# A change to a kernel

A Trainium2 kernel in Tile. Each change is traced through the code before it is run; then its result is given, and at the end why.

## The inputs

From the reference program:

~~~python
D_MODEL = 1024
BATCH = 1
SEQ = 1024
DEPTH = 1
CHUNK = 64
SGU_CHUNK = 128
SGU_WIDTH = D_MODEL // 2
SGU_GROUPS = 4
SGU_GROUP_DIM = SGU_WIDTH // SGU_GROUPS
MLSTM_WIDTH = D_MODEL // 2
MLSTM_HEADS = 4
MLSTM_V_DIM = MLSTM_WIDTH // MLSTM_HEADS
MLSTM_QK_DIM = MLSTM_V_DIM // 2
QK_TOTAL = MLSTM_HEADS * MLSTM_QK_DIM
CONV_WIDTH = 4
MIX_WIDTH = SGU_WIDTH + MLSTM_WIDTH
IN_WIDTH = 2 * SGU_WIDTH + 2 * QK_TOTAL + 2 * MLSTM_WIDTH + 2 * MLSTM_HEADS
D_FF = ((8 * D_MODEL // 3 + 127) // 128) * 128
EPS = 1e-6
kernel_name = "hybrid_sgu_mlstm_macaron_block"
_drawn_inputs = setup_inputs
def setup_inputs(seed: int = 0) -> dict:
    key = jax.random.key(seed)
    ks = jax.random.split(key, 24)
    def nrm(k, shape, scale):
        return jax.random.normal(k, shape, jnp.float32) * scale
    return {
        "x": nrm(ks[0], (BATCH, SEQ, D_MODEL), 1.0),
        "ffn1_norm": 1.0 + nrm(ks[1], (DEPTH, D_MODEL), 0.02),
        "ffn1_w_gate": nrm(ks[2], (DEPTH, D_MODEL, D_FF), D_MODEL ** -0.5),
        "ffn1_w_up": nrm(ks[3], (DEPTH, D_MODEL, D_FF), D_MODEL ** -0.5),
        "ffn1_w_down": nrm(ks[4], (DEPTH, D_FF, D_MODEL), D_FF ** -0.5),
        "mix_norm": 1.0 + nrm(ks[5], (DEPTH, D_MODEL), 0.02),
        "w_in": nrm(ks[6], (DEPTH, D_MODEL, IN_WIDTH), D_MODEL ** -0.5),
        "sgu_ln_g": 1.0 + nrm(ks[7], (DEPTH, SGU_WIDTH), 0.02),
        "sgu_ln_b": nrm(ks[8], (DEPTH, SGU_WIDTH), 0.02),
        "sgu_w": nrm(ks[9], (DEPTH, SGU_GROUPS, SGU_CHUNK, SGU_CHUNK), SGU_CHUNK ** -0.5),
        "sgu_b": 1.0 + nrm(ks[10], (DEPTH, SGU_GROUPS, SGU_CHUNK), 0.1),
        "conv_w": nrm(ks[11], (DEPTH, CONV_WIDTH, 2 * QK_TOTAL), CONV_WIDTH ** -0.5),
        "conv_b": nrm(ks[12], (DEPTH, 2 * QK_TOTAL), 0.02),
        "igate_b": nrm(ks[13], (DEPTH, MLSTM_HEADS), 0.1),
        "fgate_b": jnp.linspace(3.0, 6.0, MLSTM_HEADS, dtype=jnp.float32)[None, :]
                    + nrm(ks[14], (DEPTH, MLSTM_HEADS), 0.1),
        "mh_norm": 1.0 + nrm(ks[15], (DEPTH, MLSTM_WIDTH), 0.02),
        "w_out": nrm(ks[16], (DEPTH, MIX_WIDTH, D_MODEL), MIX_WIDTH ** -0.5),
        "ffn2_norm": 1.0 + nrm(ks[17], (DEPTH, D_MODEL), 0.02),
        "ffn2_w_gate": nrm(ks[18], (DEPTH, D_MODEL, D_FF), D_MODEL ** -0.5),
        "ffn2_w_up": nrm(ks[19], (DEPTH, D_MODEL, D_FF), D_MODEL ** -0.5),
        "ffn2_w_down": nrm(ks[20], (DEPTH, D_FF, D_MODEL), D_FF ** -0.5),
        "final_norm": 1.0 + nrm(ks[21], (D_MODEL,), 0.02),
    }
def setup_inputs(seed=0):
    import zlib
    import numpy as np
    out = dict(_drawn_inputs(seed))
    spreads = {}
    factors = {'ffn1_norm': 5.295,
     'mix_norm': 3.153,
     'sgu_ln_g': 89.904,
     'sgu_ln_b': 94.918,
     'conv_b': 37.14,
     'igate_b': 200.0,
     'mh_norm': 200.0,
     'ffn2_norm': 36.043,
     'final_norm': 20.845,
     'sgu_b': 14.236}
    for name, (base, spread) in spreads.items():
        noise = np.random.default_rng([zlib.crc32(name.encode()), seed]).standard_normal(out[name].shape)
        drawn = base * np.exp(spread * noise) if base else spread * noise
        out[name] = __import__('jax').numpy.asarray(drawn.astype(out[name].dtype))
    for name, factor in factors.items():
        out[name] = (out[name] * factor).astype(out[name].dtype)
    return out
~~~

## The kernel

This version passes the check below.

~~~python
from contextlib import ExitStack
import numpy as np
import concourse.bacc as bacc
import concourse.bass as bass
import concourse.tile as tile
from concourse import bass_utils, mybir
from concourse.masks import make_identity
F32 = mybir.dt.float32
F32R = mybir.dt.float32r
AF = mybir.ActivationFunctionType
ALU = mybir.AluOpType
PSUM = bass.MemoryType.PSUM
DRAM = bass.MemoryType.DRAM
P = 128
D = 1024
S = 1024
T = 512
NCH = S // T
KT = D // P
FF = 2816
NF = FF // P
NP = NF // 2
EPS = 1e-6
LNEXP = "natural_log_exp_and_others"
TABLES = {
    AF.Ln: LNEXP,
    AF.Exp: LNEXP,
    AF.Sqrt: "sqrt_and_others",
    AF.Silu: "silu_and_others",
    AF.Sigmoid: "sigmoid_and_others",
    AF.Gelu_apprx_tanh: "gelu_apprx_tanh_and_others",
}
NOSYNC = mybir.DependencyInfo(mybir.DependencyClass.NoSync, mybir.DependencyReason.DATA)
C_W = 32
C_B = 48
M_H = 52
G_B = 56
A_OF = {1: "A11", 2: "A12", 3: "S4", 4: "A22", 5: "S1", 6: "S2", 7: "S3"}
UNITS = ("A11", "A12", "A22", "S1", "S2", "S3", "S4")
GROUPS = ((0, 4), (4, 8), (8, 11))
STAGES = (5, 5, 7, 10, 12)
class Net:
    def __init__(self, ctx, tc, d):
        self.tc, self.nc, self.d = tc, tc.nc, d
        nc = self.nc
        def pool(name, bufs, **kw):
            return ctx.enter_context(tc.tile_pool(name=name, bufs=bufs, **kw))
        self.cp = pool("const", 1)
        self.big = pool("big", 14)
        self.xt = pool("xt", 17)
        self.st = pool("st", 3)
        self.pad = pool("pad", 1)
        self.dp = pool("dram", 1, space=DRAM)
        self.ones = self.cp.tile([P, P], F32R, name="ones")
        one = self.tmp("one", P)
        nc.vector.memset(one, 1.0)
        nc.vector.tensor_copy(self.ones, one)
        self.eps = self.cp.tile([P, 1], F32, name="eps")
        nc.vector.memset(self.eps, EPS)
        self.cols = self.cp.tile([P, d["cols"].shape[1]], F32, name="cols")
        nc.scalar.dma_start(self.cols, d["cols"])
        self.pad.tile([P, 48], F32, name="pad")
        self.ident = self.cp.tile([P, P], F32, name="ident")
        make_identity(nc, self.ident)
        self.mask = self.cp.tile([P, P], F32, name="mask")
        nc.gpsimd.memset(self.mask, 0.0)
        nc.gpsimd.affine_select(
            out=self.mask, in_=self.mask, compare_op=ALU.is_ge, fill=-1e30, base=0, pattern=[[1, P]], channel_multiplier=-1
        )
        self.loaded = None
        self.last_table = None
        self.turn = 0
        self.x = [[None] * KT for _ in range(NCH)]
    def ffn_pools(self, ctx):
        tc = self.tc
        self.rp = ctx.enter_context(tc.tile_pool(name="raw", bufs=5, reuse_waits="tile"))
        self.up = ctx.enter_context(tc.tile_pool(name="unit", bufs=4, reuse_waits="tile"))
        self.ps = ctx.enter_context(tc.tile_pool(name="ps", bufs=8, space=PSUM, reuse_waits="tile"))
    def mix_pools(self, ctx):
        tc = self.tc
        def pool(name, bufs, **kw):
            return ctx.enter_context(tc.tile_pool(name=name, bufs=bufs, reuse_waits="tile", **kw))
        self.rp = pool("mraw", 2)
        self.wp = pool("mw", 8)
        self.mp = pool("mix", 2)
        self.psg = pool("psg", 2, space=PSUM)
        self.psm = pool("psm", 3, space=PSUM)
        self.pss = pool("pss", 1, space=PSUM)
        self.wq = []
        self.wready = {}
        self.wcast, self.wsub = {}, {}
        self.wnext = 0
    def tmp(self, name, n=T):
        return self.xt.tile([P, T + 16], F32, tag="t", name=name)[:, 0:n]
    def after(self, ins, other):
        self.tc.add_manual_dep(ins.ins, other, NOSYNC, reason="not before its place")
    def table(self, out, in_, func, **kw):
        nc, tc = self.nc, self.tc
        name = TABLES[func]
        chain = []
        if name != self.loaded:
            self.loaded = name
            if name == LNEXP:
                chain.append(nc.scalar.preload_act_table_set(name))
        chain.append(nc.scalar.activation(out, in_, func, **kw))
        for ins in chain:
            if self.last_table is not None:
                tc.add_manual_dep(ins.ins, self.last_table, NOSYNC, reason="one table at a time")
            self.last_table = ins.ins.name
    def mm3(self, out, terms, start=True, stop=True):
        nc = self.nc
        n = len(terms)
        for i, (wh, wl, hh, hl) in enumerate(terms):
            nc.tensor.matmul(out, wh, hh, start=start and i == 0, stop=False, skip_group_check=True)
            nc.tensor.matmul(out, wh, hl, start=False, stop=False, skip_group_check=True)
            ins = nc.tensor.matmul(out, wl, hh, start=False, stop=stop and i == n - 1, skip_group_check=True)
        return ins
    def square(self, x, acc, pst, after=None):
        nc = self.nc
        if acc is None:
            acc = self.st.tile([P, T], F32, tag="s", name="acc")
            nc.scalar.activation(acc, x, AF.Square)
        else:
            sq = pst("sq")
            ins = nc.scalar.activation(sq, x, AF.Square)
            if after is not None:
                self.after(ins, after)
            nc.vector.tensor_add(acc, sq, acc)
        return acc
    def rstd(self, acc, hl, pst, pin=True):
        return self.rsqrt(self.total(self.hi_lo(acc, hl), pst, pin))
    def hi_lo(self, acc, hl):
        nc = self.nc
        hi, lo = hl[:, 0], hl[:, 1]
        nc.scalar.copy(hi, acc)
        nc.vector.tensor_sub(lo, acc, hi.bitcast(F32))
        return hi, lo
    def total(self, parts, pst, pin=True):
        nc = self.nc
        ps = pst("stat")
        for i, a in enumerate(parts):
            ins = nc.tensor.matmul(ps, self.ones, a, start=i == 0, stop=i == 1)
            if i == 0 and pin:
                self.tc.keep_in_program_order(ins)
        return ps
    def squares(self, c):
        nc = self.nc
        ps = self.fpsum("stat")
        for k in range(KT):
            if k % 4 == 0:
                sq = self.big.tile([P, 4, T], F32, tag="b", name="sq")
            nc.scalar.activation(sq[:, k % 4], self.x[c][k], AF.Square)
            if k % 2:
                pair = sq[:, k % 4 - 1]
                nc.vector.tensor_add(pair, pair, sq[:, k % 4])
                nc.tensor.matmul(ps, self.ones.bitcast(F32), pair, start=k == 1, stop=k == KT - 1)
        return ps
    def rsqrt(self, ps):
        nc = self.nc
        r = self.st.tile([P, T], F32, tag="s", name="rstd")
        q = self.st.tile([P, T], F32, tag="s", name="rsq")
        self.table(r, ps, AF.Ln, bias=self.eps, scale=1.0 / D)
        self.table(r, r, AF.Exp, scale=-0.5)
        nc.vector.tensor_mul(q, r, r)
        nc.vector.scalar_tensor_tensor(q, ps, D * EPS, q, op0=ALU.add, op1=ALU.mult)
        nc.vector.tensor_scalar(q, q, -0.5 / D, 1.5, op0=ALU.mult, op1=ALU.add)
        nc.vector.tensor_mul(r, r, q)
        return r
    def fpsum(self, name):
        return self.ps.tile([P, T], F32, tag="ps", name=name)
    def unit(self, name, tag=None):
        self.turn += 1
        return self.up.tile([P, 2, T], F32R, tag=tag or "uw"[self.turn % 2], name=name)
    def split(self, hi, lo, src, eng=None, after=None):
        nc = self.nc
        cast = nc.scalar.copy(hi, src)
        if after is not None:
            self.after(cast, after)
        (eng or nc.vector).tensor_sub(lo, src, hi.bitcast(F32))
        return cast.ins.name
    def load_x(self, src, k0=0, k1=KT, after=None):
        for c in range(NCH):
            for k in range(KT):
                t = self.tmp(f"x{c}{k}")
                ins = self.nc.sync.dma_start(t, src[c, :, k])
                if after is not None:
                    self.after(ins, after)
                self.x[c][k] = t
    def h_units(self, gcol, r):
        nc = self.nc
        self.h = {
            u: tuple(self.big.tile([P, 4, T], F32R, tag="b", name=f"{u}{s}") for s in ("h", "l")) for u in UNITS
        }
        def put(u, k, src, eng=None):
            self.split(self.h[u][0][:, k], self.h[u][1][:, k], src, eng)
        def norm(c, k):
            x = self.x[c][k]
            g = self.cols[:, gcol + k : gcol + k + 1]
            nc.vector.scalar_tensor_tensor(x, x, g, r[c], op0=ALU.mult, op1=ALU.mult)
            return x
        def first():
            for j, u in enumerate(("A11", "A12")):
                for k in range(4):
                    put(u, k, norm(0, 4 * j + k))
        def quads():
            x = self.x
            return [(x[0][k], x[0][4 + k], x[1][k], x[1][4 + k]) for k in range(4)]
        def s1():
            for k, (a11, a12, a21, a22) in enumerate(quads()):
                norm(1, k)
                norm(1, 4 + k)
                nc.vector.tensor_add(a21, a21, a22)
                put("S1", k, a21)
        def s2():
            for k, (a11, a12, a21, a22) in enumerate(quads()):
                nc.vector.tensor_sub(a21, a21, a11)
                put("S2", k, a21)
        def s4():
            for k, (a11, a12, a21, a22) in enumerate(quads()):
                nc.vector.tensor_sub(a12, a12, a21)
                put("S4", k, a12)
        def s3():
            for k, (a11, a12, a21, a22) in enumerate(quads()):
                nc.vector.tensor_sub(a21, a22, a21)
                put("S3", k, a21)
        def a22():
            for k, q in enumerate(quads()):
                put("A22", k, q[3])
        return first, (s1, s2, s4, s3, a22)
    def gate_up(self, n):
        nc, d = self.nc, self.d
        self.actd = {
            (u, g): self.dp.tile([q1 - q0, P, T], F32, name=f"act{n}{u}{g}")
            for u in UNITS
            for g, (q0, q1) in enumerate(GROUPS)
        }
        blocks = [(p, m) for p in range(NP) for m in ("g", "u")]
        rows, sil, fence, extra = {}, {}, {}, []
        early = 3
        def row(b, i):
            p, m = blocks[b]
            if (b, i) not in rows:
                if b == early - 1:
                    if not extra:
                        extra.append(self.big.tile([P, 4, T], F32, tag="b", name=f"r{m}"))
                    rows[b, i] = extra[0][:, 2 * i : 2 * i + 2]
                else:
                    rows[b, i] = self.rp.tile([P, 2, T], F32, tag="r", name=f"r{m}{i}")
                nc.sync.dma_start(rows[b, i].rearrange("p a t -> p (a t)"), d[f"{m}{n}"][2 * p + i])
            return rows[b, i]
        def weight(b, M):
            r0 = row(b, 0)
            if M in (1, 2):
                src = r0[:, M - 1]
            else:
                r1 = row(b, 1)
                if M == 5:
                    src = r1[:, 0]
                    nc.vector.tensor_sub(src, r1[:, 0], r0[:, 0])
                elif M == 6:
                    src = r1[:, 0]
                    nc.vector.tensor_sub(src, r1[:, 1], r1[:, 0])
                elif M == 7:
                    src = r0[:, 0]
                    nc.vector.tensor_sub(src, r1[:, 0], r0[:, 0])
                elif M == 4:
                    src = r0[:, 1]
                    nc.vector.tensor_sub(src, r0[:, 1], r1[:, 0])
                else:
                    src = r1[:, 1]
            w = self.unit("wu")
            name = self.split(w[:, 0], w[:, 1], src, after=fence.get("early"))
            if (b, M) == (early - 1, 2):
                fence["early"] = name
            return w
        bank, part = {}, {}
        place = {1: "X", 6: "X", 7: "X", 4: "X", 5: "Z", 3: "Z", 2: "W"}
        def product(b, M, w):
            ch = place[M]
            new = M in (1, 2, 5)
            if new:
                bank[b, ch] = self.fpsum("p" + ch)
            ps = bank[b, ch]
            hh, hl = self.h[A_OF[M]]
            ins = self.mm3(
                ps, [(w[:, 0, k * P : k * P + P], w[:, 1, k * P : k * P + P], hh[:, k], hl[:, k]) for k in range(4)], start=new
            )
            self.last_mm = ins.ins.name
            if (b, M) == (len(blocks) - 1, 1):
                self.gate = self.last_mm
        def evac(b, M):
            p, m = blocks[b]
            ps = bank[b, place[M]]
            key = {1: "m1", 5: "m5", 6: "u2"}.get(M)
            if key:
                part[b, key] = self.tmp(key)
                nc.scalar.copy(part[b, key], ps)
                return
            if M == 4:
                if m == "g":
                    s = self.tmp("s21")
                    self.table(s, ps, AF.Silu)
                    sil[p, "A21"] = s
                else:
                    s = sil[p, "A21"]
                    nc.vector.tensor_mul(s, ps, s)
                    finish(p)
                return
            key, name = {2: ("m1", "A11"), 3: ("u2", "A12"), 7: ("m5", "A22")}[M]
            t = part.pop((b, key))
            nc.vector.tensor_add(t, ps, t)
            if m == "g":
                self.table(t, t, AF.Silu)
                sil[p, name] = t
            else:
                s = sil[p, name]
                nc.vector.tensor_mul(s, t, s)
                store(p, name, s)
        def store(p, u, t):
            g = next(i for i, (q0, q1) in enumerate(GROUPS) if q0 <= p < q1)
            nc.sync.dma_start(self.actd[u, g][p - GROUPS[g][0]], t)
        def finish(p):
            a11, a12, a21, a22 = (sil.pop((p, q)) for q in ("A11", "A12", "A21", "A22"))
            s1 = a21
            nc.vector.tensor_add(s1, a21, a22)
            store(p, "S1", s1)
            s2, s3, s4 = (self.tmp(q) for q in ("S2", "S3", "S4"))
            nc.vector.tensor_sub(s2, s1, a11)
            store(p, "S2", s2)
            nc.vector.tensor_sub(s3, a22, s2)
            store(p, "S3", s3)
            nc.vector.tensor_sub(s4, a12, s2)
            store(p, "S4", s4)
        steps = [(b, M) for M in (1, 2) for b in range(early)]
        steps += [(b, M) for M in (5, 6, 3, 7, 4) for b in range(early)][:-1]
        for b in range(early, len(blocks)):
            steps += [(b, 1), (b - 1, 4)] + [(b, M) for M in (2, 5, 6, 3, 7)]
        steps.append((len(blocks) - 1, 4))
        return steps, weight, product, evac
    def run(self, steps, weight, product, evac, ahead, hold=0, stages=(), at=(), early=()):
        held = []
        ready = {}
        n = len(steps)
        for what, lead in early:
            for i in range(min(lead, n)):
                what(*steps[i])
        for i in range(min(ahead, n)):
            ready[i] = weight(*steps[i])
        for i, (b, M) in enumerate(steps):
            for what, lead in early:
                if i + lead < n:
                    what(*steps[i + lead])
            product(b, M, ready.pop(i))
            if i < hold:
                held.append((b, M))
            else:
                evac(b, M)
            if i + ahead < len(steps):
                ready[i + ahead] = weight(*steps[i + ahead])
            for when, what in stages:
                if when == i:
                    what()
            if i == hold:
                for step in held:
                    evac(*step)
            for when, what in at:
                if when == (b, M):
                    what()
    def down(self, n, xsrc, hook, order, early=None):
        nc, d = self.nc, self.d
        gate = self.gate
        quad, strm, bank = {}, {}, {}
        def part(p, i, j):
            if p not in quad:
                quad[p] = (self.big.tile([P, 4, T], F32, tag="b", name="wq"), set())
            t, have = quad[p]
            q = 2 * i + j
            if q not in have:
                have.add(q)
                ins = nc.sync.dma_start(t[:, q], d[f"d{n}"][2 * p + i, :, j * T : j * T + T])
                self.after(ins, gate)
            return t[:, q]
        def stream(M, p):
            u = A_OF[M]
            g = next(i for i, (q0, q1) in enumerate(GROUPS) if q0 <= p < q1)
            q0, q1 = GROUPS[g]
            if (u, g) not in strm:
                strm[u, g] = self.big.tile([P, 4, T], F32, tag="b", name="as")
            t = strm[u, g][:, p - q0]
            if (u, "p", p) not in strm:
                strm[u, "p", p] = t
                ins = nc.sync.dma_start(t, self.actd[u, g][p - q0])
                self.after(ins, gate)
            return t
        source = {1: (0, 0), 2: (1, 0), 5: (0, 1), 6: (0, 1), 7: (0, 0), 4: (1, 0), 3: (1, 1)}
        def fetch(M, p):
            stream(M, p)
            part(p, *source[M])
            if M == 6:
                part(p, 1, 1)
        def diff(M, p):
            src = part(p, *source[M])
            if M == 5:
                nc.vector.tensor_sub(src, src, part(p, 0, 0))
            elif M == 6:
                nc.vector.tensor_sub(src, part(p, 1, 1), src)
            elif M == 7:
                nc.vector.tensor_sub(src, part(p, 0, 1), src)
            elif M == 4:
                nc.vector.tensor_sub(src, src, part(p, 0, 1))
        def units(M, p):
            a = self.unit("au", "u")
            self.split(a[:, 0], a[:, 1], stream(M, p))
            w = self.unit("wu", "w")
            self.split(w[:, 0], w[:, 1], part(p, *source[M]))
            return a, w
        place = {1: "X", 6: "X", 7: "X", 4: "X", 5: "Z", 3: "Z", 2: "W"}
        adds = {1: (0, 0), 2: (0, 0), 5: (1, 4), 6: (0, 4), 3: (0, 4), 7: (1, 4), 4: (1, 0)}
        left = {(c, k): 0 for c in range(NCH) for k in range(KT)}
        for M in order:
            c, k0 = adds[M]
            for j in range(4):
                left[c, k0 + j] += 1
        def product(M, p, aw):
            a, w = aw
            ch = place[M]
            new = p == 0 and M in (1, 2, 5)
            for j in range(4):
                if new:
                    bank[ch, j] = self.fpsum("p" + ch)
                s = slice(j * P, j * P + P)
                ins = self.mm3(bank[ch, j], [(w[:, 0, s], w[:, 1, s], a[:, 0], a[:, 1])], start=new, stop=p == NP - 1)
            self.last_mm = ins.ins.name
        def evac(M, p):
            if p < NP - 1:
                return
            c, k0 = adds[M]
            self.evacs = []
            for j in range(4):
                x = self.x[c][k0 + j]
                ins = nc.vector.scalar_tensor_tensor(x, bank[place[M], j], 0.5, x, op0=ALU.mult, op1=ALU.add)
                self.evacs.append(ins)
                left[c, k0 + j] -= 1
                if left[c, k0 + j] == 0:
                    hook(c, k0 + j)
        steps = [(M, p) for M in order for p in range(NP)]
        hooks = [((order[0], 3), lambda: self.load_x(xsrc, after=self.last_mm))]
        if early:
            hooks.append(early)
        self.run(steps, units, product, evac, ahead=3, at=hooks, early=((fetch, 8), (diff, 5)))
    def plan(self, key, src):
        self.wq.append((key, src))
    def prepare(self, upto):
        nc = self.nc
        while self.wnext < min(upto, len(self.wq)):
            key, src = self.wq[self.wnext]
            self.wnext += 1
            raw = self.rp.tile([P, 1024], F32, tag="mr", name="raw")
            nc.sync.dma_start(raw, src)
            hi = self.wp.tile([P, 1024], F32R, tag="w", name="whi")
            if key == "gates":
                h3, r3 = (t.rearrange("p (k m) -> p k m", m=P) for t in (hi, raw))
                nc.scalar.copy(h3[:, :, 0:64], r3[:, :, 0:64])
                nc.vector.tensor_sub(h3[:, :, 64:P], r3[:, :, 64:P], h3[:, :, 0:64].bitcast(F32))
                self.wready[key] = hi
                continue
            lo = self.wp.tile([P, 1024], F32R, tag="w", name="wlo")
            cast = nc.scalar.copy(hi, raw)
            self.wcast[key] = cast.ins.name
            self.wsub[key] = nc.vector.tensor_sub(lo, raw, hi.bitcast(F32)).ins.name
            self.wready[key] = (hi, lo)
    def weight(self, key, ahead):
        at = next(i for i, (k, _) in enumerate(self.wq) if k == key)
        self.prepare(at + 1 + ahead)
        return self.wready[key]
    def norm(self, c, gcol, r, after=None):
        nc = self.nc
        hi = [self.big.tile([P, 4, T], F32R, tag="b", name=f"hh{c}{j}") for j in range(2)]
        lo = [self.big.tile([P, 4, T], F32R, tag="b", name=f"hl{c}{j}") for j in range(2)]
        for k in range(KT):
            h = self.tmp("hn")
            g = self.cols[:, gcol + k : gcol + k + 1]
            nc.vector.scalar_tensor_tensor(h, self.x[c][k], g, r, op0=ALU.mult, op1=ALU.mult)
            a, b = hi[k // 4][:, k % 4], lo[k // 4][:, k % 4]
            cast = nc.scalar.copy(a, h)
            if after is not None:
                self.after(cast, after)
            nc.vector.tensor_sub(b, h, a.bitcast(F32))
        return [(hi[k // 4][:, k % 4], lo[k // 4][:, k % 4]) for k in range(KT)]
    def plan_mix(self):
        d = self.d
        for key in ("qk0", "qk1", "gates", "qk2", "qk3"):
            self.plan(key, d["wg"] if key == "gates" else d["wqk"][int(key[2])])
        for key, n in (("u", 4), ("v", 4), ("o", 4), ("r", 4), ("w", 8)):
            for i in range(n):
                self.plan(f"{key}{i}", d["w" + key][i])
    def block(self, key, c, h, middle=None):
        wh, wl = self.weight(key, 2)
        self.turn += 1
        if key[0] in "uq" and self.turn % 2:
            ps = self.psm.tile([P, T], F32, tag="po", name="pb")
        else:
            ps = self.psg.tile([P, T], F32, tag="pg", name="pg")
        terms = [(wh[:, k * P : k * P + P], wl[:, k * P : k * P + P], *h[c][k]) for k in range(KT)]
        self.mm3(ps, terms[:4], stop=False)
        if middle:
            middle()
        ins = self.mm3(ps, terms[4:], start=False)
        self.log.append(ins.ins.name)
        return ps
    def tokens(self, key, n, h):
        nc = self.nc
        w = [self.weight(f"{key}{i}", 1) for i in range(4)]
        ps = self.psg.tile([P, T], F32, tag="pg", name="pt")
        c, t0 = n // 4, (n % 4) * P
        for k in range(KT):
            wh, wl = (a[:, (k % 2) * T : (k % 2) * T + T] for a in w[k // 2])
            hh, hl = (a[:, t0 : t0 + P] for a in h[c][k])
            nc.tensor.matmul(ps, hh, wh, start=k == 0, stop=False)
            nc.tensor.matmul(ps, hh, wl, start=False, stop=False)
            nc.tensor.matmul(ps, hl, wh, start=False, stop=k == KT - 1)
        return ps
    def rows(self, name):
        return self.big.tile([P, 4, T], F32, tag="b", name=name).rearrange("p (b a) t -> p b (a t)", b=2)
    def gate_rows(self):
        nc = self.nc
        t = self.rows("Rf")
        self.R, self.f = t[:, 0], t[0:4, 1]
        nc.gpsimd.memset(self.R[0:64], 0.0)
    def gate_block(self, c, h):
        nc = self.nc
        gb = self.cols[:, G_B : G_B + 2]
        w = self.weight("gates", 2)
        ps = self.psg.tile([P, T], F32, tag="pg", name="pgate")
        for k in range(KT):
            wk = w[:, k * P : k * P + P]
            nc.tensor.matmul(ps, wk, h[c][k][0], start=k == 0, stop=False)
            nc.tensor.matmul(ps, wk, h[c][k][1], start=False, stop=k == KT - 1)
        cs = slice(c * T, c * T + T)
        def evac():
            for j, row in ((0, self.R[0:4, cs]), (1, self.f[:, cs])):
                nc.vector.tensor_scalar_add(row, ps[32 * j : 32 * j + 4], gb[0:4, j : j + 1])
                nc.vector.tensor_add(row, row, ps[64 + 32 * j : 68 + 32 * j])
        return evac
    def gate_math(self):
        nc = self.nc
        R, f = self.R, self.f
        ig = R[0:4]
        ew, lk = self.rows("ew"), self.rows("lk")
        e, w, l, keep = ew[0:4, 0], ew[0:4, 1], lk[0:4, 0], lk[0:4, 1]
        nc.gpsimd.memset(keep, 1.0)
        nc.gpsimd.memset(keep.rearrange("p (n t) -> p n t", t=P)[:, :, 0:1], 0.0)
        nc.scalar.activation(e, f, AF.Abs)
        self.table(e, e, AF.Exp, scale=-1.0)
        nc.vector.tensor_scalar_add(w, e, 1.0)
        self.table(l, w, AF.Ln)
        nc.vector.scalar_tensor_tensor(e, w, -1.0, e, op0=ALU.add, op1=ALU.subtract)
        self.table(w, l, AF.Exp, scale=-1.0)
        nc.vector.tensor_mul(e, e, w)
        nc.vector.tensor_sub(l, l, e)
        nc.vector.scalar_tensor_tensor(f, f, 0.0, l, op0=ALU.min, op1=ALU.subtract)
        b, m = e, w
        nc.vector.tensor_tensor_scan(b, keep, f, 0.0, op0=ALU.mult, op1=ALU.add)
        nc.vector.tensor_tensor_scan(m, f, ig, 0.0, op0=ALU.add, op1=ALU.max)
        nc.vector.tensor_sub(ig, ig, b)
        nc.vector.tensor_sub(f, b, m)
        nc.gpsimd.tensor_scalar_max(R[32:36], m, -88.0)
        self.table(R[32:36], R[32:36], AF.Exp, scale=-1.0)
        m3, f3, l3 = (t.rearrange("p (n t) -> p n t", t=P) for t in (m, f, l))
        mp = self.cp.tile([P, 8, 1], F32, name="mp")[0:4]
        nc.vector.memset(mp[:, 0:1], 0.0)
        nc.vector.tensor_copy(mp[:, 1:8], m3[:, 0:7, P - 1 : P])
        nc.vector.tensor_add(l3, f3, mp.to_broadcast([4, 8, P]))
        self.table(l, l, AF.Exp)
        self.scr = self.dp.tile([2, 4, S], F32, name="scr")
        nc.scalar.dma_start(self.scr[0], f)
        nc.scalar.dma_start(self.scr[1], l)
    def mix(self, h, x1, stats, rest, tail, nstats, nrest):
        nc, d = self.nc, self.d
        self.log = []
        self.gate_rows()
        qkt = [self.rows(f"qk{c}") for c in range(2)]
        qk = [qkt[j // 2][:, j % 2] for j in range(4)]
        halo = [self.mp.tile([P, 3], F32, tag=f"halo{j}", name=f"halo{j}", bufs=1) for j in range(4)]
        def qk_block(j, c, middle=None):
            cw = self.cols[:, C_W + 4 * j : C_W + 4 * j + 4]
            cb = self.cols[:, C_B + j : C_B + j + 1]
            ps = self.block(f"qk{j}", c, h, middle)
            oc = qk[j][:, c * T : c * T + T]
            raw = self.tmp("qkraw", T + 3)
            nc.scalar.copy(raw[:, 3 : T + 3], ps)
            nc.scalar.activation(oc, ps, AF.Identity, bias=cb, scale=cw[:, 3:4])
            if c == 0:
                nc.gpsimd.memset(raw[:, 0:3], 0.0)
                nc.gpsimd.tensor_copy(halo[j], raw[:, T : T + 3])
            else:
                nc.gpsimd.tensor_copy(raw[:, 0:3], halo[j])
            def conv():
                for i in (2, 1, 0):
                    nc.vector.scalar_tensor_tensor(
                        oc, raw[:, i : i + T], cw[:, i : i + 1], oc, op0=ALU.mult, op1=ALU.add
                    )
            return conv
        conv = [qk_block(0, 0), qk_block(1, 0, stats)]
        rest()
        gate = self.gate_block(0, h)
        conv.append(qk_block(2, 0))
        gate()
        for f in conv:
            f()
        conv = [qk_block(0, 1), qk_block(1, 1)]
        gate = self.gate_block(1, h)
        gate()
        self.gate_math()
        for f in conv:
            f()
        qk_block(2, 1)()
        for c in range(NCH):
            qk_block(3, c)()
        u = [self.big.tile([P, 4, T], F32, tag="b", name=f"u{c}") for c in range(NCH)]
        def u_block(j):
            for c in range(NCH):
                ps = self.block(f"u{j}", c, h)
                self.table(u[c][:, j], ps, AF.Gelu_apprx_tanh)
        for j in range(3):
            u_block(j)
        pr = self.psm.tile([P, 8, 36], F32, tag="po", name="rT")
        for n in range(8):
            nc.tensor.transpose(pr[:, n], self.R[0:36, n * P : n * P + P], self.ident[0:36, 0:36])
        rT = self.mp.tile([P, 8, 36], F32, tag="rT", name="rTs", bufs=1)
        nc.vector.tensor_copy(rT, pr)
        u_block(3)
        lnp = [self.tmp(f"lnp{i}") for i in range(2)]
        sgp = [self.tmp(f"sgp{i}").rearrange("p (g t) -> p g t", g=4) for i in range(2)]
        for i in range(2):
            nc.scalar.dma_start(lnp[i], d["ln"][i].partition_broadcast(P))
        nc.scalar.dma_start(sgp[0], d["sgw"])
        nc.scalar.dma_start(sgp[1], d["sgb"].partition_broadcast(P))
        nc.gpsimd.memset(sgp[0][64:128, :, 0:64], 0.0)
        v = []
        mv = self.mp.tile([P, 8, 2], F32, tag="mv", name="mv", bufs=1)
        for n in range(8):
            ps = self.tokens("v", n, h)
            vt = self.tmp("v")
            v.append(vt)
            self.table(vt, ps, AF.Gelu_apprx_tanh)
            st = self.mp.tile([P, 6], F32, tag="bn", name="bn")
            nc.vector.bn_stats(st, vt)
            nc.vector.bn_aggr(mv[:, n], st)
        for j in range(4):
            self.table(qk[j], qk[j], AF.Silu)
            if j >= 2:
                nc.vector.tensor_scalar_mul(qk[j], qk[j], 0.125)
        o0 = self.block("o0", 0, h)
        o1 = self.block("o0", 1, h)
        rs = self.mp.tile([P, 8, 1], F32, tag="rs", name="rs", bufs=1)
        self.table(rs, mv[:, :, 1:2], AF.Sqrt, bias=self.eps)
        nc.vector.reciprocal(rs, rs)
        for n in range(8):
            c, i = n // 4, n % 4
            vt = v[n]
            nc.vector.scalar_tensor_tensor(vt, vt, mv[:, n, 0:1], lnp[0], op0=ALU.subtract, op1=ALU.mult)
            nc.vector.scalar_tensor_tensor(vt, vt, rs[:, n], lnp[1], op0=ALU.mult, op1=ALU.add)
            po = self.psm.tile([P, 4, P], F32, tag="po", name="sgu")
            for g in range(4):
                nc.tensor.matmul(po[:, g], vt[:, g * P : g * P + P], sgp[0][:, g], start=True, stop=True)
            y = self.tmp("sy").rearrange("p (g t) -> p g t", g=4)
            nc.vector.tensor_add(y, po, sgp[1])
            uv = u[c][:, :, i * P : i * P + P]
            nc.gpsimd.tensor_mul(uv, uv, y)
        so = [self.big.tile([P, 4, T], F32, tag="b", name=f"so{c}") for c in range(NCH)]
        for j in range(4):
            for c in range(NCH):
                ps = (o0, o1)[c] if j == 0 else self.block(f"o{j}", c, h)
                self.table(so[c][:, j], ps, AF.Sigmoid)
        abc = [[self.tmp(f"abc{b}{c}") for c in range(NCH)] for b in range(2)]
        for b in range(2):
            for c in range(NCH):
                for hh in range(2):
                    src = self.scr[1, 2 * b + hh, c * T : c * T + T]
                    nc.sync.dma_start(abc[b][c][64 * hh : 64 * hh + 64], src.partition_broadcast(64))
        st = {}
        C = [None] * 9
        def part_a(n):
            s = st[n] = {}
            tk = slice(n * P, n * P + P)
            c, tc = n // 4, slice((n % 4) * P, (n % 4) * P + P)
            nb = self.st.tile([P, 4, P], F32, tag="s", name="nb")
            nc.sync.dma_start(nb, self.scr[0, :, tk].partition_broadcast(P))
            ps = self.tokens("r", n, h)
            va = s["va"] = self.mp.tile([P, 4, P + 1], F32, tag="va", name="va")
            nc.gpsimd.memset(va[:, :, P : P + 1], 1.0)
            nc.scalar.copy(va[:, :, 0:P], ps.rearrange("p (h v) -> p h v", v=P))
            pst = [self.psg.tile([P, 2, P], F32, tag="pu", name=f"pst{i}") for i in range(2)]
            for hd in range(4):
                r = slice(64 * (hd % 2), 64 * (hd % 2) + 64)
                ins = nc.tensor.matmul(
                    pst[hd % 2][:, hd // 2], qk[2 + hd // 2][r, tk], qk[hd // 2][r, tk], start=True, stop=True
                )
                if hd == 0:
                    self.tc.keep_in_program_order(ins)
            E = self.tmp("E").rearrange("p (g t) -> p g t", g=4)
            for hd in range(4):
                nc.vector.scalar_tensor_tensor(
                    E[:, hd], nb[:, hd], rT[:, n, hd : hd + 1], self.mask, op0=ALU.add, op1=ALU.min
                )
            self.table(E, E, AF.Exp)
            W = s["W"] = self.tmp("W").rearrange("p (g t) -> p g t", g=4)
            W2, E2 = (t.rearrange("p (b i) t -> p i b t", i=2) for t in (W, E))
            for i in range(2):
                nc.vector.tensor_mul(W2[:, i], E2[:, i], pst[i])
            if n < 7:
                pk = self.psm.tile([P, 2, P], F32, tag="po", name="pk")
                for b in range(2):
                    nc.tensor.transpose(pk[:, b], qk[2 + b][:, tk], self.ident)
                kE = s["kE"] = self.mp.tile([P, 4, 64], F32, tag="kE", name="kE")
                nc.vector.tensor_mul(
                    kE, pk.rearrange("p b (h e) -> p (b h) e", e=64), E[:, :, P - 1 : P].to_broadcast([P, 4, 64])
                )
            if n > 0:
                qa = s["qa"] = self.mp.tile([P, 2, P], F32, tag="qa", name="qa")
                for b in range(2):
                    nc.gpsimd.tensor_mul(qa[:, b], qk[b][:, tk], abc[b][c][:, tc])
        def part_b(n):
            s = st[n]
            va, W = s["va"], s["W"]
            pn = [self.psm.tile([P, 2, P + 1], F32, tag="po", name="pn") for _ in range(2)]
            for hd in range(4):
                o = pn[hd % 2][:, hd // 2]
                nc.tensor.matmul(o, W[:, hd], va[:, hd], start=True, stop=n == 0)
                if n > 0:
                    r = slice(64 * (hd % 2), 64 * (hd % 2) + 64)
                    nc.tensor.matmul(o, s["qa"][r, hd // 2], C[n][r, hd // 2], start=False, stop=True)
            if n < 7:
                pc = self.psm.tile([P, 2, P + 1], F32, tag="po", name="pc")
                C[n + 1] = self.mp.tile([P, 2, P + 1], F32, tag="C", name="C")
                for hd in range(4):
                    r = slice(64 * (hd % 2), 64 * (hd % 2) + 64)
                    nc.tensor.matmul(pc[r, hd // 2], s["kE"][:, hd], va[:, hd], start=True, stop=True)
                if n == 0:
                    nc.vector.tensor_copy(C[1], pc)
                else:
                    e = (n % 4) * P + P - 1
                    for b in range(2):
                        nc.vector.scalar_tensor_tensor(
                            C[n + 1][:, b], C[n][:, b], abc[b][n // 4][:, e : e + 1], pc[:, b], op0=ALU.mult, op1=ALU.add
                        )
            dn = self.mp.tile([P, 4, 1], F32, tag="dn", name="dn")
            dn2 = dn.rearrange("p (b i) o -> p i b o", i=2)
            for i in range(2):
                nc.scalar.activation(dn2[:, i], pn[i][:, :, P : P + 1], AF.Abs)
            nc.vector.tensor_max(dn, dn, rT[:, n, 32:36].unsqueeze(2))
            nc.vector.reciprocal(dn, dn)
            hh = s["hh"] = self.tmp("hh").rearrange("p (g t) -> p g t", g=4)
            hh2 = hh.rearrange("p (b i) v -> p i b v", i=2)
            for i in range(2):
                nc.vector.tensor_mul(hh2[:, i], pn[i][:, :, 0:P], dn2[:, i].to_broadcast([P, 2, P]))
            sq = self.tmp("hsq").rearrange("p (g t) -> p g t", g=4)
            nc.scalar.activation(sq, hh, AF.Square)
            ss = self.mp.tile([P, 4, 1], F32, tag="ss", name="ss")
            nc.vector.tensor_reduce(ss, sq, axis=mybir.AxisListType.X, op=ALU.add)
            self.table(ss, ss, AF.Ln, bias=self.eps, scale=1.0 / P)
            self.table(ss, ss, AF.Exp, scale=-0.5)
            nc.gpsimd.tensor_mul(hh, hh, ss.to_broadcast([P, 4, P]))
        def part_c(n):
            s = st.pop(n)
            c, t0 = n // 4, (n % 4) * P
            py = self.pss.tile([P, 4, P], F32, tag="st", name="py")
            for hd in range(4):
                nc.tensor.transpose(py[:, hd], s["hh"][:, hd], self.ident)
            for hd in range(4):
                y = so[c][:, hd, t0 : t0 + P]
                mh = self.cols[:, M_H + hd : M_H + hd + 1]
                nc.vector.scalar_tensor_tensor(y, py[:, hd], mh, y, op0=ALU.mult, op1=ALU.mult)
        yh = [None, None]
        def split(c):
            out = []
            for j in range(2):
                hi = self.big.tile([P, 4, T], F32R, tag="b", name=f"yh{c}{j}")
                lo = self.big.tile([P, 4, T], F32R, tag="b", name=f"yl{c}{j}")
                for k in range(4):
                    src = u[c][:, k] if j == 0 else so[c][:, k]
                    nc.scalar.copy(hi[:, k], src)
                    nc.gpsimd.tensor_sub(lo[:, k], src, hi[:, k].bitcast(F32))
                    out.append((hi[:, k], lo[:, k]))
            yh[c] = out
        def w_out(ds, c):
            for k in ds:
                xt = self.tmp("x2")
                ins = nc.sync.dma_start(xt, x1[c, :, k])
                self.after(ins, self.log[-2])
                self.x[c][k] = xt
                ps = self.block(f"w{k}", c, yh)
                nc.vector.tensor_add(xt, ps, xt)
                tail(c, k)
        part_a(0)
        for n in range(7):
            part_a(n + 1)
            part_b(n)
            if n > 0:
                part_c(n - 1)
            if n == 5:
                split(0)
        w_out(range(0, 1), 0)
        part_b(7)
        part_c(6)
        w_out(range(1, 3), 0)
        part_c(7)
        split(1)
        w_out(range(3, 4), 0)
        w_out(range(0, 4), 1)
        w_out(range(4, 8), 0)
        w_out(range(4, 5), 1)
        nstats(0)
        w_out(range(5, 6), 1)
        nrest(0)
        w_out(range(6, 8), 1)
def layer(ctx, tc, d):
    net = Net(ctx, tc, d)
    nc = tc.nc
    r = [None, None]
    def mixst(name):
        return net.pss.tile([P, T], F32, tag="st", name=name)
    def mixsq(name):
        return net.psg.tile([P, T], F32, tag="pu", name=name)
    def mixhl():
        return net.wp.tile([P, 2, T], F32R, tag="w", name="sp")
    order = (2, 1, 5, 6, 3, 7, 4)
    x1 = net.dp.tile([NCH, P, KT, T], F32, name="x1")
    x2 = net.dp.tile([NCH, P, KT, T], F32, name="x2")
    with ExitStack() as f1:
        net.ffn_pools(f1)
        net.load_x(d["x"])
        r[0] = net.rsqrt(net.squares(0))
        ps = net.squares(1)
        first, kinds = net.h_units(0, r)
        first()
        r[1] = net.rsqrt(ps)
        net.run(*net.gate_up(1), ahead=6, hold=6, stages=list(zip(STAGES, kinds)))
        accs = [None, None]
        count = [0, 0]
        h = [None, None]
        pending = []
        def tail(c, k):
            if c and k < 4:
                pending.append(k)
                return
            finish(c, k)
        def finish(c, k):
            ins = nc.scalar.dma_start(x1[c, :, k], net.x[c][k])
            after = net.wcast["qk0"] if c and k < 4 else None
            if after:
                net.after(ins, after)
            accs[c] = net.square(net.x[c][k], accs[c], net.tmp, after)
            count[c] += 1
            if c == 0 and count[c] == KT:
                r[0] = net.rstd(accs[0], net.unit("sp"), net.fpsum)
        def early():
            h[0] = net.norm(0, 8, r[0], net.last_mm)
        net.down(1, d["x"], tail, order, ((4, 5), early))
    with ExitStack() as m:
        net.mix_pools(m)
        net.plan_mix()
        net.prepare(2)
        for ins in net.evacs:
            net.after(ins, net.wsub["qk0"])
        for k in pending:
            finish(1, k)
        def stats1():
            r[1] = net.rstd(accs[1], mixhl(), mixst)
        def rest1():
            h[1] = net.norm(1, 8, r[1])
        accs2 = [None, None]
        def tail2(c, k):
            nc.scalar.dma_start(x2[c, :, k], net.x[c][k])
            accs2[c] = net.square(net.x[c][k], accs2[c], mixsq)
        r2 = [None, None]
        h2 = []
        def nstats(c):
            r2[c] = net.rstd(accs2[c], mixhl(), mixst)
        def nrest(c):
            h2.extend(net.h_units(16, r2))
            h2[0]()
        net.mix(h, x1, stats1, rest1, tail2, nstats, nrest)
    with ExitStack() as f2:
        net.ffn_pools(f2)
        sums = net.hi_lo(accs2[1], net.unit("sp"))
        def stats2():
            r2[1] = net.rsqrt(net.total(sums, net.fpsum, False))
        stages = [(1, stats2)] + list(zip(STAGES, h2[1]))
        net.run(*net.gate_up(2), ahead=6, hold=6, stages=stages)
        accs3 = [None, None]
        count3 = [0, 0]
        last = {}
        def output(c, ps):
            rf = net.rsqrt(ps)
            for j in range(KT):
                o = net.x[c][j]
                nc.vector.scalar_tensor_tensor(o, o, net.cols[:, 24 + j : 25 + j], rf, op0=ALU.mult, op1=ALU.mult)
                (nc.sync if j % 2 else nc.scalar).dma_start(d["out"][c, :, j], o)
        def tail3(c, k):
            x = net.x[c][k]
            count3[c] += 1
            if c == 0 or k >= 4:
                accs3[c] = net.square(x, accs3[c], net.tmp)
                if count3[c] == KT:
                    output(c, net.total(net.hi_lo(accs3[c], net.unit("sp")), net.fpsum))
                return
            ones = net.ones.bitcast(F32)
            if count3[c] == 5:
                last["ps"] = net.fpsum("stat")
                nc.tensor.matmul(last["ps"], ones, accs3[c], start=True, stop=False)
            sq = net.unit("sq").bitcast(F32)[:, 0]
            nc.scalar.activation(sq, x, AF.Square)
            nc.tensor.matmul(last["ps"], ones, sq, start=False, stop=count3[c] == KT)
            if count3[c] == KT:
                output(c, last["ps"])
        net.down(2, x2, tail3, order)
def blocks(w):
    n = w.shape[1] // P
    return np.ascontiguousarray(w.reshape(KT, P, n, P).transpose(2, 1, 0, 3)).reshape(n, P, D)
def pairs(w):
    return np.ascontiguousarray(w.reshape(4, 2, P, T).transpose(0, 2, 1, 3)).reshape(4, P, D)
def kernel(**inputs):
    a = {k: np.asarray(v) for k, v in inputs.items()}
    arr = {}
    arr["x"] = np.ascontiguousarray(a["x"][0].reshape(NCH, T, KT, P).transpose(0, 3, 2, 1))
    cols = [a[k].reshape(KT, P).T for k in ("ffn1_norm", "mix_norm", "ffn2_norm", "final_norm")]
    cols.append(a["conv_w"][0].reshape(4, 4, P).transpose(2, 1, 0).reshape(P, 16))
    cols.append(a["conv_b"].reshape(4, P).T)
    cols.append(a["mh_norm"].reshape(4, P).T)
    gb = np.zeros((P, 2), np.float32)
    gb[0:4, 0] = a["igate_b"][0]
    gb[0:4, 1] = a["fgate_b"][0]
    cols.append(gb)
    arr["cols"] = np.ascontiguousarray(np.concatenate(cols, axis=1))
    for n in (1, 2):
        arr[f"g{n}"] = blocks(a[f"ffn{n}_w_gate"][0])
        arr[f"u{n}"] = blocks(a[f"ffn{n}_w_up"][0])
        arr[f"d{n}"] = np.ascontiguousarray(a[f"ffn{n}_w_down"][0].reshape(NF, P, D))
    w = a["w_in"][0]
    arr["wu"] = blocks(w[:, 0:512])
    arr["wv"] = pairs(w[:, 512:1024])
    arr["wqk"] = blocks(w[:, 1024:1536])
    arr["wr"] = pairs(w[:, 1536:2048])
    arr["wo"] = blocks(w[:, 2048:2560])
    wg = np.zeros((D, P), np.float32)
    for i in (0, 64):
        wg[:, i : i + 4] = w[:, 2560:2564]
        wg[:, i + 32 : i + 36] = w[:, 2564:2568]
    arr["wg"] = blocks(wg)[0]
    arr["ww"] = blocks(a["w_out"][0])
    arr["ln"] = np.ascontiguousarray(np.stack([a["sgu_ln_g"][0], a["sgu_ln_b"][0]]))
    arr["sgw"] = np.ascontiguousarray(a["sgu_w"][0].transpose(2, 0, 1))
    arr["sgb"] = np.ascontiguousarray(a["sgu_b"][0])
    nc = bacc.Bacc("TRN2", target_bir_lowering=False, num_devices=1)
    d = {k: nc.dram_tensor(k, list(v.shape), F32, kind="ExternalInput").ap() for k, v in arr.items()}
    d["out"] = nc.dram_tensor("out", [NCH, P, KT, T], F32, kind="ExternalOutput").ap()
    with ExitStack() as ctx:
        tc = ctx.enter_context(tile.TileContext(nc))
        layer(ctx, tc, d)
    res = bass_utils.run_bass_kernel_spmd(nc, [arr], core_ids=[0])
    out = np.asarray(res.results[0]["out"])
    return np.ascontiguousarray(out.transpose(0, 3, 2, 1).reshape(1, S, D))
~~~

## The check

Each version is built for the chip and then run in the instruction-level simulator with its race detector on. The run must end, and the outputs must be finite and agree with the reference within bounds. A version can fail by a data race, a semaphore race, a deadlock, NaN or inf, wrong values, a read of memory that it has not written, or a refusal by the build. The simulator fills memory that was never written with NaN and refuses most reads of bytes that still belong to an earlier tile. Tile gives a tile its slot at its first write; tiles of one tag take their slots in the order in which the code first writes them, while other ready work may be reordered; a deadlock over slots is found when the kernel is built.

## Change 1, to the kernel above

~~~diff
--- before.py
+++ after.py
@@ -38,7 +38,7 @@
 A_OF = {1: "A11", 2: "A12", 3: "S4", 4: "A22", 5: "S1", 6: "S2", 7: "S3"}
 UNITS = ("A11", "A12", "A22", "S1", "S2", "S3", "S4")
 GROUPS = ((0, 4), (4, 8), (8, 11))
-STAGES = (5, 5, 7, 10, 12)
+STAGES = (5, 6, 9, 12, 14)
 class Net:
     def __init__(self, ctx, tc, d):
         self.tc, self.nc, self.d = tc, tc.nc, d
@@ -235,7 +235,7 @@
             for g, (q0, q1) in enumerate(GROUPS)
         }
         blocks = [(p, m) for p in range(NP) for m in ("g", "u")]
-        rows, sil, fence, extra = {}, {}, {}, []
+        rows, sil, fence, extra, first = {}, {}, {}, [], []
         early = 3
         def row(b, i):
             p, m = blocks[b]
@@ -270,7 +270,7 @@
                     src = r1[:, 1]
             w = self.unit("wu")
             name = self.split(w[:, 0], w[:, 1], src, after=fence.get("early"))
-            if (b, M) == (early - 1, 2):
+            if (b, M) == (early, 2):
                 fence["early"] = name
             return w
         bank, part = {}, {}
@@ -293,7 +293,12 @@
             ps = bank[b, place[M]]
             key = {1: "m1", 5: "m5", 6: "u2"}.get(M)
             if key:
-                part[b, key] = self.tmp(key)
+                if M == 1 and b <= early:
+                    if not first:
+                        first.append(self.big.tile([P, 4, T], F32, tag="b", name="m"))
+                    part[b, key] = first[0][:, b]
+                else:
+                    part[b, key] = self.tmp(key)
                 nc.scalar.copy(part[b, key], ps)
                 return
             if M == 4:
@@ -331,10 +336,11 @@
             store(p, "S3", s3)
             nc.vector.tensor_sub(s4, a12, s2)
             store(p, "S4", s4)
-        steps = [(b, M) for M in (1, 2) for b in range(early)]
+        steps = [(b, M) for M in (1, 2) for b in range(early)] + [(early, 1), (early, 2)]
         steps += [(b, M) for M in (5, 6, 3, 7, 4) for b in range(early)][:-1]
         for b in range(early, len(blocks)):
-            steps += [(b, 1), (b - 1, 4)] + [(b, M) for M in (2, 5, 6, 3, 7)]
+            steps += ([] if b == early else [(b, 1)]) + [(b - 1, 4)]
+            steps += [(b, M) for M in ((5, 6, 3, 7) if b == early else (2, 5, 6, 3, 7))]
         steps.append((len(blocks) - 1, 4))
         return steps, weight, product, evac
     def run(self, steps, weight, product, evac, ahead, hold=0, stages=(), at=(), early=()):
@@ -836,7 +842,7 @@
         first, kinds = net.h_units(0, r)
         first()
         r[1] = net.rsqrt(ps)
-        net.run(*net.gate_up(1), ahead=6, hold=6, stages=list(zip(STAGES, kinds)))
+        net.run(*net.gate_up(1), ahead=6, hold=0, stages=list(zip(STAGES, kinds)))
         accs = [None, None]
         count = [0, 0]
         h = [None, None]
@@ -888,7 +894,7 @@
         def stats2():
             r2[1] = net.rsqrt(net.total(sums, net.fpsum, False))
         stages = [(1, stats2)] + list(zip(STAGES, h2[1]))
-        net.run(*net.gate_up(2), ahead=6, hold=6, stages=stages)
+        net.run(*net.gate_up(2), ahead=6, hold=0, stages=stages)
         accs3 = [None, None]
         count3 = [0, 0]
         last = {}
~~~

### Trace

1. Hunks in order.
- `STAGES` becomes (5, 6, 9, 12, 14): the step after which s1, s2, s4, s3, a22 are traced. They write units S1, S2, S4, S3, A22 (tag "b"), and the first four update `self.x` in place.
- A new list `first`, fresh on each `gate_up` call.
- The fence moves from weight (2,2) to weight (3,2): NoSync edges among ScalarE casts.
- `evac` with M == 1 and b <= 3 writes slice b of a new `big` tile "m" [P,4,T], tag "b", instead of an `xt` tile.
- Steps (3,1), (3,2) are moved to the front: pools `raw` (5, tag "r"), `unit` (tags u, w, 4 each), `ps` (8).
- `hold=0` in both `run` calls: each evac is traced straight after its product.

2. New step list: 0 (0,1), 1 (1,1), 2 (2,1), 3 (0,2), 4 (1,2), 5 (2,2), 6 (3,1), 7 (3,2), 8-10 M=5, 11-13 M=6, 14-16 M=3, 17-19 M=7, 20 (0,4), 21 (1,4), 22 (2,4), 23 (3,5), 24 (3,6), 25 (3,3), 26 (3,7), 27 (4,1), 28 (3,4). The count is 8+14+5+18×7+1 = 154 = 22×7, so no step is lost or doubled.

3. Is every unit written before a product reads it? A stage at i is traced after `product` i.
- S1: stage 5, first read at step 8.
- S2: stage 6, read at 11.
- S4 (`A_OF[3]`): stage 9, read at 14.
- S3: stage 12, read at 17.
- A22: stage 14, read at 20.

The chain s1, s2, s4, s3, a22 keeps its order. `r[1]` exists before `run` in FFN1, and `stats2` at stage 1 precedes s1 in FFN2. All five reads are covered.

4. In-place weights per block still run in the order 1, 2, 5, 6, 3, 7, 4. The silu pairing needs the "g" evac before the "u" evac. For p=1 (blocks 2 and 3), `sil[1,"A11"]` is set at step 5 and read at 7, A12 at 16 and 25, A22 at 19 and 26, A21 at 22 and 28. For p=0 the pairs are 3/4, 14/15, 17/18, 20/21. The values are unchanged.

5. Tile "m": `nc.scalar.copy(part[b,key], ps)` writes slices 0, 1, 2, 3 at steps 0, 1, 2, 6; index 3 is inside dimension 4. `tensor_add(t, ps, t)` at M=2 reads the same slice after its write, with one PSUM input. Slices 0 and 2 then serve as `sil[p,"A11"]` until `finish(0)` (step 21) and `finish(1)` (step 28), so "m" is released after step 28.

6. Does `big` (14 slots) still suffice? Demand in FFN1 is 14 unit tiles, `extra` and "m": 16. In write order: A11h/l, A12h/l (4), `extra` (5), "m" (6), S1 (8), S2 (10), S4 (12), S3 (14). A22h and A22l need two releases, and step 20 needs both.
- `extra` holds block 2 rows; its last reader is weight (2,4), traced at i=16 for step 22.
- "m" is released after step 28, whose product, like that of step 20, reads A22, so it cannot help.
- A11h/l are read by every `(b,1)` product, through block 21: `hh, hl = self.h[A_OF[M]]`. A12 is likewise read by every `(b,2)`. All 14 units live to the end of `gate_up`.

7. That gives 14 units plus `extra` = 15 for the passing code too, against `bufs=14`, and this must be resolved. There the write order is 4, `extra` 5, S1 7, S2 9, S4 11, S3 13, A22h 14, and A22l waits for `extra`. Its last reader, weight (2,4), was the step at old index 21: 18 (0,4), 19 (1,4), 20 (3,1), 21 (2,4). With `ahead=6` it is traced at i=15. It needs a `unit` slot; the alternating tags give 8 slots, so weight 21 needs only product 13 done, ahead of step 18, which first reads A22. `extra` frees, and A22l takes that slot. One detail: `put("A22", k)` traces the `tensor_sub` into A22l at stage 12, before weight 21 in code. The two have different tags, so the scheduler may run weight 21 first. The passing code thus has exactly one tile in excess and exactly one early release.

8. The same count for the new code. After S3 all 14 slots are taken: A11 2, A12 2, `extra`, "m", S1 2, S2 2, S4 2, S3 2. Weight (2,4) is index 22 and needs product 14 done for its unit slot, which can happen. `extra` is freed, and A22h takes its slot. A22l needs a further release.
- The twelve other unit tiles have readers up to block 21, and those matmuls sit behind products that need A22.
- Is there any order in which the scheduler frees one first? "m" is freed only after `nc.vector.tensor_sub(s2, s1, a11)` in `finish(0)` and `finish(1)`. `finish(p)` needs `sil[p,"A21"]`, from the M=4 evac, whose product runs `matmul(out, wh, hl, ...)` on A22l. So "m" waits on A22l by data, whatever the order.
- Freeing A11 needs all 22 `(b,1)` products before any `(b,4)`. Each X bank is held until its M=4 evac, and `ps` has 8 banks; the `raw` rows are also held until weight (b,4). That path is shut.
- A12: the `(b,2)` products need `raw` and `unit` slots, first written in code order, with weights for M=4 among them holding unit slots until their products run. Eight unit slots stop at weight 27. S1, S2, S3 and S4 are bound in the same way.
- The `sq` tiles of `squares` are released before this point and are not in the 14.

A22l waits for a slot, and every holder waits on A22l. The cycle is closed.

9. Remaining places. In `raw`, weights 0-5 load (0,0), (1,0); weight 6 loads (3,0); weights 8 and 9 load (0,1), (1,1): 5 slots. Weight 23 needs (3,1), after weight 20 frees block 0. It fits. In `ps`, X0-X3 are live, W banks are transient, and Z0-Z2 bring the total to 7, within 8. With `hold=0`, `i == hold` loops over an empty `held`. The fence is set after weight 7's own `split`, so there is no self-edge, and its edges point backward. Pool sizes are unchanged, so SBUF use does not grow. FFN2 repeats the count of step 8.

10. Weighing. Steps 2-5 and 9 find no fault in values, unwritten reads or operand legality. Step 8 finds 16 tiles of tag "b" for 14 slots with a single early release, and the wait on "m" runs through a data dependency, so it holds on every schedule. A deadlock over slots is found at build, before any simulation. The forecast is a deadlock on the slot for A22l in the first `gate_up`.

Verdict before the run: it deadlocks (chance of passing: 4 in 100).

### Result

The version deadlocked.

~~~text
DeadlockException: Deadlock detected!
Tile A22l_186 (needed by I-611, InstTensorTensor from kernel.py::179) is waiting for a slot of tag 'b' of pool 'big' (bufs=14); all of that tag's slots are held by A11h_181, A11l_182, A12h_183, A12l_184, A22h_185, S1h_187, S1l_188, S2h_189, S2l_190, S3h_191, S3l_192, S4h_193, S4l_194, m_285.
Tile wu_811 (needed by I-812, InstTensorCopy from kernel.py::176) is waiting for a slot of tag 'w' of pool 'unit' (bufs=4); all of that tag's slots are held by wu_607, wu_652, wu_726, wu_773.
Tile rg1_1081 (needed by I-1082, InstDMACopy from kernel.py::249) is waiting for a slot of tag 'r' of pool 'raw' (bufs=5); all of that tag's slots are held by rg0_1024, rg0_753, rg1_808, ru0_894, ru1_950.
If the tiles on a line above must be live at the same time, raise bufs= for their tag or give some of them another tag.
  line 965, in kernel: with ExitStack() as ctx:
~~~

## Trying a fix

Step 8 already found this fault: A22l_186 wants a fifteenth slot of 'b', while m_285 and 13 unit tiles hold bufs=14. The blocked wu_811 and rg1_1081 are further waits. Keeping the M == 1 copies in `xt` removes m_285 alone, without enlarging `big`.

~~~diff
--- before.py
+++ after.py
@@ -236,5 +236,5 @@
         }
         blocks = [(p, m) for p in range(NP) for m in ("g", "u")]
-        rows, sil, fence, extra, first = {}, {}, {}, [], []
+        rows, sil, fence, extra = {}, {}, {}, []
         early = 3
         def row(b, i):
@@ -294,10 +294,5 @@
             key = {1: "m1", 5: "m5", 6: "u2"}.get(M)
             if key:
-                if M == 1 and b <= early:
-                    if not first:
-                        first.append(self.big.tile([P, 4, T], F32, tag="b", name="m"))
-                    part[b, key] = first[0][:, b]
-                else:
-                    part[b, key] = self.tmp(key)
+                part[b, key] = self.tmp(key)
                 nc.scalar.copy(part[b, key], ps)
                 return
~~~

Tag "b" falls to 15 tiles, and `extra` frees one for A22l. The new risk is `xt`: one slot is spare until s2 frees four. s1 and s2 need no evacuation, and X0-X3 with W0-W3 fit eight banks meanwhile. Through step 19 the ten temporaries fit 1 + 12 slots freed by s2, s4 and s3. In FFN2 the "stat" bank frees before W3 needs it. A pass is likely. Chance of passing: 87 in 100.

The patched version passed the check.

The run confirms that, without tile "m", both `gate_up` calls get their slots; the patched version was not run on a chip. The patch cures the fault for the check. It gives up one part of the change: the M == 1 copies of blocks 1 to 3 have no storage of their own and wait for `xt` slots that s2 frees. Both hunks were tested together, and the first only drops a list left unused.

## Why change 1 failed

The check's statement gives a tile its slot at its first write, and the slot stays taken until the tile's last reader. So a tile in excess of `bufs=14` is harmless only if another is released without needing it. The passing kernel had one in excess, and `extra` protected it, because weight (2,4) releases it without needing A22. The patched version has that count again.

On a chip. The build stops while the instructions are being ordered, so no program exists and nothing reaches a chip.

The trace in hindsight. Step 8 decided it, on the count of step 6. One figure in step 8 is false: "Eight unit slots stop at weight 27". Product 20 needs A22l, but product 24, (3,6), reads S2 and not A22, so it can run and free its slot of tag "w", the tag of the even steps, which weight 28 then takes. The four "w" slots stay held by the weights of steps 20, 22, 26 and 28, and the weight of step 30 is the one that waits. The result shows that, after `extra`, the scheduler's reordering freed no further slot of tag "b". The repeat in FFN2 from step 9 was not reached in the failing build; the patched version passed through both calls.

To carry over. When a change puts a temporary into a pool tag that is already full, follow it through in-place updates and aliases to its true last reader. If this reader depends on a tile still waiting for a slot of the same tag, check that enough other holders are released without needing that tile.
